# A change to a kernel

A Trainium2 kernel in Tile. Each change is traced through the code before it is run; then its result is given, and at the end why.

## The inputs

From the reference program:

~~~python
D_MODEL = 1024
BATCH = 1
SEQ = 256
DEPTH = 2
N_A_LAYERS = (DEPTH + 1) // 2
N_B_LAYERS = DEPTH - N_A_LAYERS
HEAD_DIM = 64
MEM_HEADS = 4
MEM_WIDTH = MEM_HEADS * HEAD_DIM
PRIMARY_WIDTH = D_MODEL - MEM_WIDTH
B_HEADS = PRIMARY_WIDTH // HEAD_DIM
CONV_CH = PRIMARY_WIDTH
CONV_WIDTH = 31
D_FF = 256 * ((8 * D_MODEL // 3 + 255) // 256)
MOBA_BLOCK = 256
MOBA_TOPK = 3
Q_CHUNK = 16
ROPE_THETA = 500000.0
ROPE_DIM = HEAD_DIM // 4
EPS = 1e-6
kernel_name = 'conformer_conv_moba_yoco_hybrid'
_drawn_inputs = setup_inputs
def setup_inputs(seed: int = 0) -> dict:
    key = jax.random.key(seed)
    it = iter(jax.random.split(key, 64))
    def w(shape, fan_in):
        return jax.random.normal(next(it), shape, jnp.float32) * fan_in ** -0.5
    def gain(shape):
        return 1.0 + 0.01 * jax.random.normal(next(it), shape, jnp.float32)
    def bias(shape):
        return 0.01 * jax.random.normal(next(it), shape, jnp.float32)
    x = jax.random.normal(next(it), (BATCH, SEQ, D_MODEL), jnp.float32)
    mem = jax.random.normal(next(it), (BATCH, 256, D_MODEL), jnp.float32)
    offsets = jax.random.randint(next(it), (BATCH, 1), 0, 8192, dtype=jnp.int32)
    positions = (offsets + jnp.arange(SEQ, dtype=jnp.int32)[None, :]).astype(jnp.int32)
    return {
        'x': x, 'mem': mem, 'positions': positions,
        'ffn1_norm_g': gain((DEPTH, D_MODEL)),
        'ffn1_w_gate': w((DEPTH, D_MODEL, D_FF), D_MODEL),
        'ffn1_w_up': w((DEPTH, D_MODEL, D_FF), D_MODEL),
        'ffn1_w_down': w((DEPTH, D_FF, D_MODEL), D_FF),
        'mix_norm_g': gain((DEPTH, D_MODEL)),
        'mem_norm_g': gain((DEPTH, D_MODEL)),
        'w_mem_kv': w((DEPTH, D_MODEL, 2 * MEM_WIDTH), D_MODEL),
        'mem_q_norm_g': gain((DEPTH, HEAD_DIM)),
        'mem_k_norm_g': gain((DEPTH, HEAD_DIM)),
        'w_o': w((DEPTH, PRIMARY_WIDTH + MEM_WIDTH, D_MODEL), PRIMARY_WIDTH + MEM_WIDTH),
        'ffn2_norm_g': gain((DEPTH, D_MODEL)),
        'ffn2_w_gate': w((DEPTH, D_MODEL, D_FF), D_MODEL),
        'ffn2_w_up': w((DEPTH, D_MODEL, D_FF), D_MODEL),
        'ffn2_w_down': w((DEPTH, D_FF, D_MODEL), D_FF),
        'a_w_in': w((N_A_LAYERS, D_MODEL, 2 * CONV_CH + MEM_WIDTH), D_MODEL),
        'a_dw_kernel': w((N_A_LAYERS, CONV_WIDTH, 1, CONV_CH), CONV_WIDTH),
        'a_dw_bias': bias((N_A_LAYERS, CONV_CH)),
        'a_ln_g': gain((N_A_LAYERS, CONV_CH)),
        'a_ln_b': bias((N_A_LAYERS, CONV_CH)),
        'kv_norm_g': gain((D_MODEL,)),
        'w_kv': w((D_MODEL, 2 * PRIMARY_WIDTH), D_MODEL),
        'k_norm_g': gain((HEAD_DIM,)),
        'b_w_in': w((N_B_LAYERS, D_MODEL, PRIMARY_WIDTH + MEM_WIDTH), D_MODEL),
        'b_q_norm_g': gain((N_B_LAYERS, HEAD_DIM)),
    }
def setup_inputs(seed=0):
    import zlib
    import numpy as np
    out = dict(_drawn_inputs(seed))
    spreads = {}
    factors = {'ffn1_norm_g': 8.0,
     'mix_norm_g': 8.0,
     'mem_norm_g': 8.0,
     'mem_q_norm_g': 8.0,
     'mem_k_norm_g': 8.0,
     'ffn2_norm_g': 8.0,
     'a_dw_bias': 35.936,
     'a_ln_g': 64.0,
     'a_ln_b': 64.0,
     'kv_norm_g': 34.272,
     'k_norm_g': 35.813,
     'b_q_norm_g': 38.359}
    for name, (base, spread) in spreads.items():
        noise = np.random.default_rng([zlib.crc32(name.encode()), seed]).standard_normal(out[name].shape)
        drawn = base * np.exp(spread * noise) if base else spread * noise
        out[name] = __import__('jax').numpy.asarray(drawn.astype(out[name].dtype))
    for name, factor in factors.items():
        out[name] = (out[name] * factor).astype(out[name].dtype)
    return out
~~~

## The kernel

This version passes the check below. Parts that the changes do not touch are left out, as marked.

~~~python
from contextlib import ExitStack
import numpy as np
import concourse.bass as bass
import concourse.tile as tile
from concourse import mybir
from concourse._compat import with_exitstack
F32 = mybir.dt.float32
F32R = mybir.dt.float32r
BF16 = mybir.dt.bfloat16
I32 = mybir.dt.int32
AF = mybir.ActivationFunctionType
ALU = mybir.AluOpType
AX = mybir.AxisListType
P = 128
DM = 1024
KD = DM // P
SEQ = 256
# ... lines 18 to 20 left out
HD = 64
MEM_HEADS = 4
MW = MEM_HEADS * HD
# ... lines 24 to 31 left out
EPS = 1e-6
SCALE = HD ** -0.5
CH = 2048
HC = 1024
# ... lines 36 to 84 left out
V_FFN1, V_MIX, V_MEM, V_FFN2, V_KV = 0, 16, 32, 48, 64
# ... lines 86 to 98 left out
def tile_kernel(ctx: ExitStack, tc: tile.TileContext, w, xT, memT, pos, vec, hg, const, wave, bias, taps, out):
    nc = tc.nc
    cp = ctx.enter_context(tc.tile_pool(name="cp", bufs=1))
    wp = ctx.enter_context(tc.tile_pool(name="wp", bufs=3))
    yp = ctx.enter_context(tc.tile_pool(name="yp", bufs=2))
    tp = ctx.enter_context(tc.tile_pool(name="tp", bufs=2))
    ps = ctx.enter_context(tc.tile_pool(name="ps", bufs=2, space=bass.MemoryType.PSUM))
    cst = cp.tile([P, NCONST], F32, name="cst")
    vt = cp.tile([P, NV], F32, name="vt")
    gt = cp.tile([P, NG * HD], F32, name="gt")
    pt = cp.tile([P, NT], I32, name="pt")
    x = cp.tile([P, KD, SEQ], F32, name="x")
    mT = cp.tile([P, KD, SEQ], F32, name="mT", tag="t8k")
    ident = cst[:, C_ID:C_ID + P]
    busy = cp.tile([P, 512], BF16, name="busy")
    nc.vector.memset(busy, 1.0)
    pw = ps.tile([P, 512], F32, name="pw", tag="sc", bufs=2)
    for i in range(WARM):
# ... lines 117 to 122 stand in the diff
    q = HC // 2
    for tiles, cols in ((slice(0, 1), slice(0, q)), (slice(1, 2), slice(q, HC)), (slice(2, 4), slice(HC, CH)),
                        (slice(4, KD), None)):
        nc.sync.dma_start(x[:, tiles], xT[:, tiles])
        if cols is not None:
            nc.sync.dma_start(raw0[:, cols], w[0][:, cols])
    nc.scalar.activation(warm, onec, AF.Silu)
    mhalf = cp.tile([P, 16], F32, name="mhalf")
    nc.vector.memset(mhalf, -0.5)
    state = {"chunk": 0, "half": 0, "raw": None, "order": "", "last": {}, "between": None, "made": [], "low_at": 0}
    def behind(i, other):
        tc.add_manual_dep(i.ins, other.ins.name,
                          mybir.DependencyInfo(mybir.DependencyClass.NoSync, mybir.DependencyReason.DATA),
                          reason="issue order")
    def in_order(engine, i):
        last = state["last"].get(engine)
        if engine in state["order"] and last is not None:
            behind(i, last)
        state["last"][engine] = i
# ... lines 142 to 148 left out
    def tables(func):
        behind(A(nc.scalar.activation(warm, onec, func)), state["func"])
    def mmul(*a, **k):
        return in_order("P", nc.tensor.matmul(*a, **k))
    def transp(*a, **k):
        i = in_order("P", nc.tensor.transpose(*a, **k))
        if state["between"] is not None:
            behind(i, state["between"])
            state["between"] = i
    def load_chunk(n):
        if n == 0:
            return raw0
        raw = wp.tile([P, CH], F32, name=f"raw{n}", tag="raw", bufs=3)
# ... lines 162 to 167 left out
    def half_hi():
# ... lines 169 to 172 left out
        wh = wp.tile([P, HC], F32R, name=f"wh{n}_{h}", tag="wh", bufs=4)
        wl = wp.tile([P, HC + P], F32R, name=f"wl{n}_{h}", tag="wl", bufs=4)[:, state["low_at"]:state["low_at"] + HC]
        state["chunk"], state["half"] = (n, 1) if h == 0 else (n + 1, 0)
        q = HC // 2 if n < 2 else HC
        parts = [slice(c, c + q) for c in range(0, HC, q)]
        def hi(s):
            state["act"] = nc.scalar.activation(wh[:, s], raw[:, s], AF.Copy)
            return state["act"]
        def lo(s):
            state["dve"] = nc.vector.tensor_tensor(wl[:, s], raw[:, s], wh[:, s].bitcast(F32), op=ALU.subtract)
            return state["dve"]
        return wh, wl, parts, hi, lo
    def half_chunk():
        if state["made"]:
            return state["made"].pop(0)
        wh, wl, parts, hi, lo = half_hi()
        for s in parts:
# ... lines 190 to 197 left out
    def mm3(o, wt, y, k, first, last, **kw):
        h, l = wt
        i = mmul(o, h, y[:, k, 0], start=first, stop=False, **kw)
        mmul(o, h, y[:, k, 1], start=False, stop=False, **kw)
        mmul(o, l, y[:, k, 0], start=False, stop=last, **kw)
        return i
    def mm2(o, wt, y, k, first, last, turn=None):
        h, l = wt
        a = mmul(o, h, y[:, k].rearrange("p a s -> p (a s)"), start=first, stop=False)
        if turn is not None:
            state["between"] = a
            turn()
            last_turn, state["between"] = state["between"], None
        b = mmul(o[:, :SEQ], l, y[:, k, 0], start=False, stop=last)
        if turn is not None:
            behind(b, last_turn)
# ... lines 214 to 216 left out
    def mm_group2(o, y, turns):
        for k, wt in enumerate(tiles_of(1)):
            mm2(o, wt, y, k, k == 0, k == KD - 1, turns.get(k))
    def both_halves(name, o, tag):
        c = tp.tile([P, SEQ], F32, name=name + "c", tag="cvq")
        nc.scalar.activation(c, o[:, SEQ:], AF.Copy)
        a = tp.tile([P, SEQ], F32, name=name, tag=tag)
        nc.vector.tensor_tensor(a, o[:, :SEQ], c, op=ALU.add)
        return a
    def mm3_tok(o, wh, wl, y, t, k, c, first, last):
        s = slice(t * P, (t + 1) * P)
        mmul(o, y[:, k, 0, s], wh[:, c], start=first, stop=False)
        mmul(o, y[:, k, 0, s], wl[:, c], start=False, stop=False)
        mmul(o, y[:, k, 1, s], wh[:, c], start=False, stop=last)
    def psum(name, tag="mm", bufs=4):
        return ps.tile([P, 512], F32, name=name, tag=tag, bufs=bufs)
# ... lines 233 to 236 left out
    def scaled_split(y, src, k, g, on_dve=False):
        yh, yl = y[:, :, 0], y[:, :, 1]
        if on_dve:
            h = nc.vector.tensor_scalar(yh[:, k], src, vt[:, g + k:g + k + 1], None, op0=ALU.mult)
        else:
            h = nc.scalar.activation(yh[:, k], src, AF.Copy, scale=vt[:, g + k:g + k + 1])
        return h, nc.vector.scalar_tensor_tensor(yl[:, k], src, vt[:, g + k:g + k + 1], yh[:, k].bitcast(F32),
                                                 op0=ALU.mult, op1=ALU.subtract)
    def square_sum(name, acc, src, first, adder=nc.gpsimd):
        if first:
            nc.scalar.activation(acc, src, AF.Square)
        else:
            sq = tp.tile([P, SEQ], F32, name=name, tag="sq")
            nc.scalar.activation(sq, src, AF.Square)
            adder.tensor_tensor(acc, acc, sq, op=ALU.add)
    def mean_cols(name, acc):
        pr = psum(name + "p", "aux", 2)
        for i in range(NT):
            mmul(pr[:, i:i + 1], acc[:, i * P:(i + 1) * P], onec, start=True, stop=True)
        v = tp.tile([P, NT], F32, name=name + "v", tag="rv")
        nc.vector.tensor_scalar(v, pr[:, :NT], EPS, None, op0=ALU.add)
        state["stat"] = state["last"]["P"]
        return v
    def rstd_cols(name, acc):
        v = mean_cols(name, acc)
        r = tp.tile([P, NT], F32, name=name, tag="rc", bufs=3)
        nc.gpsimd.tensor_tensor(r, v, mhalf[:, :NT], op=ALU.pow)
        return r
    def query_eps(name, v):
        e = cp.tile([P, NT], F32, name=name, tag="qe")
        nc.vector.tensor_scalar(e, v, HD * EPS, None, op0=ALU.mult)
        return e
    def bcast_rows(name, r):
        pb = psum(name + "p", "aux", 2)
        for i in range(NT):
            transp(pb[:, i * P:(i + 1) * P], r[:, i:i + 1].to_broadcast([P, P]), ident)
        state["rows"] = state["last"]["P"]
        rb = tp.tile([P, SEQ], F32, name=name, tag="rb")
        nc.vector.tensor_copy(rb, pb[:, :SEQ])
        return rb
    def new_acc(name):
        return tp.tile([P, SEQ], F32, name=name, tag="acc")
    def ffn(name, y, acc, nexts, store=False, hook=None, after=None, hook_down=None, r=None, plan=None):
        state["low_at"] = LOW_AT
        plan = plan or {}
        rows_at = [j for (j, _, _), what in plan.items() if what == "rows"]
        n = KF * 2 * SEQ
        hs = cp.tile([P, n + P], F32R, name=name + "hs", tag="hs")
        hs = hs[:, GATED_AT:GATED_AT + n].rearrange("p (k h s) -> p k h s", k=KF, h=2)
# ... lines 286 to 298 stand in the diff
            s = tp.tile([P, SEQ], F32, name=f"{name}s{j}", tag="s")
            state["func"] = nc.scalar.activation(s, g, AF.Silu)
            if store:
                nc.gpsimd.tensor_tensor(s, s, rb, op=ALU.mult)
            if callable(h):
                h = h()
            nc.vector.tensor_tensor(h, h, s, op=ALU.mult)
            nc.scalar.activation(hs[:, j, 0], h, AF.Copy)
            nc.vector.tensor_tensor(hs[:, j, 1], h, hs[:, j, 0].bitcast(F32), op=ALU.subtract)
        for j in range(KF):
            if hook and j > 1:
                with tc.issue_after(state["act"].ins), tc.issue_after(state["dve"].ins), \
                        tc.issue_after(state["sync"].ins):
                    hook(j)
            if first and j == 0:
                four = [psum(f"{name}{'gu'[i % 2]}{i // 2}") for i in range(4)]
                it = tiles_of(4)
                state["order"] = "P"
                for k in range(KD):
                    wts = [next(it) for _ in four]
                    for o, (wh, _) in zip(four, wts):
                        mmul(o, wh, y[:, k].rearrange("p a s -> p (a s)"), start=k == 0, stop=False)
                    for at in range(2):
                        for i in range(KEEP.get((k, at), 0)):
                            mmul(pw, busy[:, :P], busy, start=True, stop=True)
                        if at == 0:
                            for o, (_, wl) in zip(four, wts):
                                mmul(o[:, :SEQ], wl, y[:, k, 0], start=False, stop=k == KD - 1)
                state["order"] = ""
                acc = new_acc(name + "acc0")
                behind(nc.scalar.dma_start(cst, const), state["act"])
                sq = cp.tile([P, KD, SEQ], F32, name="sq0", tag="kv")
                for k in range(KD):
                    nc.scalar.activation(sq[:, k], x[:, k], AF.Square)
                n = KD
                while n > 1:
                    n //= 2
                    add = nc.vector.tensor_tensor(acc if n == 1 else sq[:, :n].rearrange("p k s -> p (k s)"),
                                                  sq[:, :n].rearrange("p k s -> p (k s)"),
                                                  sq[:, n:2 * n].rearrange("p k s -> p (k s)"), op=ALU.add)
                    if n == KD // 2:
                        behind(add, state["dve"])
            if first and j < 2:
                pg, pu = four[2 * j:2 * j + 2]
            else:
                at = ("sc", 2) if first and j == 2 else ()
                pg, pu = psum(f"{name}g{j}", *at), psum(f"{name}u{j}", *at)
                if j == 0:
                    wts = [list(tiles_of(1)) for _ in range(2)]
                    for ks in (range(KD - 1), (KD - 1,)):
                        for o, wt in zip((pg, pu), wts):
                            for k in ks:
                                mm2(o, wt[k], y, k, k == 0, k == KD - 1)
# ... lines 352 to 359 stand in the diff
                    halves[j] = both_halves(f"{name}gs{j}", pg, "g"), both_halves(f"{name}h{j}", pu, "h")
                continue
            if rb is None:
                rb = norm["rb"]
            halves[j] = pg, pu
            for i in sorted(halves):
                g, h = halves.pop(i)
                if i > 1 or not rows_at:
                    g, h = both_halves(f"{name}gs{i}", g, "g"), (lambda i=i, h=h: both_halves(f"{name}h{i}", h, "h"))
                gated(i, g, h, rb)
        if after:
            tables(after)
        ys = [y_tiles(f"{name}y{i}", Y_AT.get(f"{name}y{i}", 16)) for i in range(len(nexts))]
        acc = new_acc(name + "acc")
        it = tiles_of(KD * KF // 8)
        for m in range(KD):
            po = psum(f"{name}o{m}")
# ... lines 377 to 379 left out
            both_sums = m < KD - 1 or not store
# ... lines 381 to 385 left out
            if store:
                d = both_halves(f"{name}d{m}", po, "g") if both_sums else po[:, :SEQ]
                nc.vector.scalar_tensor_tensor(x[:, m], d, 0.5, x[:, m], op0=ALU.mult, op1=ALU.add)
# ... lines 389 to 391 left out
            nc.vector.scalar_tensor_tensor(d, d, 0.5, rb, op0=ALU.mult, op1=ALU.mult)
            nc.vector.tensor_tensor(x[:, m], d, x[:, m], op=ALU.add)
            for yy, g in zip(ys, nexts):
                state["ends"] = scaled_split(yy, x[:, m], m, g)
            square_sum(f"{name}q{m}", acc, x[:, m], m == 0, nc.vector if m == KD - 1 else nc.gpsimd)
        state["low_at"] = 0
        return ys, acc
    def heads_norm(name, t, n):
        sq = tp.tile([P, MW], F32, name=name + "q", tag="sq")
        nc.scalar.activation(sq[:, :n * HD], t, AF.Square)
        ms = tp.tile([P, 4], F32, name=name + "m", tag="ms")
        nc.vector.tensor_reduce(ms[:, :n], sq[:, :n * HD].rearrange("p (h d) -> p h d", d=HD), axis=AX.X, op=ALU.add)
        return ms
    def rope(name, q, cos, sin, a=None, b=None, on=lambda i: i):
        n, h = q.shape[1:3]
        if a is None:
            a = tp.tile([P, n, h, ROT], F32, name=name + "a", tag="ra")
            b = tp.tile([P, n, h, ROT], F32, name=name + "b", tag="rbb")
        def heads(table):
            return table[:, :, None, :].to_broadcast([P, n, h, table.shape[2]])
        on(nc.vector.tensor_tensor(a, q[:, :, :, :ROT], heads(cos), op=ALU.mult))
        on(nc.vector.tensor_tensor(b[:, :, :, :HALF], q[:, :, :, HALF:ROT], heads(sin[:, :, :HALF]), op=ALU.mult))
        on(nc.vector.tensor_tensor(b[:, :, :, HALF:], q[:, :, :, :HALF], heads(sin[:, :, HALF:]), op=ALU.mult))
        on(nc.vector.tensor_tensor(q[:, :, :, :ROT], a, b, op=ALU.add))
    def gain_b(g, n):
        return gt[:, None, g * HD:(g + 1) * HD].to_broadcast([P, n, HD])
    def to_heads_T(name, src, dst, pair0, t, tag="aux", scale=1.0):
        pp = psum(name, tag, 2)
        for i in range(2):
            transp(pp[:, i * P:(i + 1) * P], src[:, i * P:(i + 1) * P], ident)
        nc.scalar.activation(dst[:, pair0:pair0 + 2, t * P:(t + 1) * P],
                             pp[:, :2 * P].rearrange("p (a b) -> p a b", a=2), AF.Copy, scale=scale)
    def proj(name, y, *uses):
        os_ = [psum(f"{name}{t}") for t in range(NT)]
# ... lines 426 to 438 left out
    def keys(name, r, g, dst, pair0, rot, defer=None, gq=None):
        scale = 1.0 if gq is None else vt[:, V_QG + gq:V_QG + gq + 1]
        def use(t, o):
            tt = tp.tile([P, MW], F32, name=f"{name}t{t}", tag="tok")
            nc.scalar.activation(tt, o, AF.Copy, scale=r[:, t:t + 1])
            ms = heads_norm(f"{name}s{t}", tt, 4)
            v = tp.tile([P, 4], F32, name=f"{name}v{t}", tag="hv")
            nc.vector.tensor_scalar(v, ms, 1.0 / HD, EPS, op0=ALU.mult, op1=ALU.add)
            rk = tp.tile([P, 4], F32, name=f"{name}r{t}", tag="hr")
            nc.gpsimd.tensor_tensor(rk, v, mhalf[:, :4], op=ALU.pow)
            t3 = tt.rearrange("p (h d) -> p h d", d=HD)
            nc.vector.tensor_tensor(t3, t3, rk[:, :, None].to_broadcast([P, 4, HD]), op=ALU.mult)
            nc.gpsimd.tensor_tensor(t3, t3, gain_b(g, 4), op=ALU.mult)
# ... lines 452 to 455 left out
            if defer is None:
# ... lines 457 to 460 left out
    def values(name, r, dst, col0):
        def use(t, o):
            nc.scalar.activation(dst[:, t, col0:col0 + MW], o, AF.Copy, scale=r[:, t:t + 1])
        return use
# ... lines 465 to 476 left out
    def stepper():
        steps = {}
        def step(name):
            def add(f):
                assert name not in steps, name
                steps[name] = f
            return add
        return steps, step
    def heads_pair(step, place, pr, pTs, cat, name, qT, kT, v, pair, causal, kc, s_tag, o_tag):
# ... lines 486 to 489 left out
        nb, sm, rs = ([place(NT) for _ in range(2)] for _ in range(3))
# ... lines 491 to 555 left out
        def _():
            o = at["o"] = psum(f"{name}o", *o_tag)
            for e in range(2):
                mmul(o[hs[e], :SEQ], v[:, 0, vc[e]], pTs[e][:, :SEQ], start=True, stop=False)
            for e in range(2):
                if causal:
                    mmul(o[hs[e], P:SEQ], v[:, 1, vc[e]], pTs[e][:, SEQ:SEQ + P], start=False, stop=True)
                else:
                    mmul(o[hs[e], :SEQ], v[:, 1, vc[e]], pTs[e][:, SEQ:], start=False, stop=True)
        @step(f"{name}.hi")
        def _():
            A(nc.scalar.activation(cat()[:, kc, 0], at["o"][:, :SEQ], AF.Copy))
        @step(f"{name}.lo")
        def _():
            V(nc.vector.tensor_tensor(cat()[:, kc, 1], at["o"][:, :SEQ], cat()[:, kc, 0].bitcast(F32),
                                      op=ALU.subtract))
# ... lines 572 to 576 left out
    def mem_kv(layer, y, rm):
        kT = cp.tile([P, 2, SEQ], F32, name=f"mk{layer}", tag="mk")
        v = cp.tile([P, NT, MW], F32, name=f"mv{layer}", tag="mv")
        proj(f"mkv{layer}", y, keys(f"mk{layer}", rm, G_MK + layer, kT, 0, False, None, 2), values(f"mv{layer}", rm, v, 0))
        return kT, v
    def out_sums(name):
        o = []
        for m in range(0, KD, 2):
            po = psum(f"{name}o{m}")
            o += [po[:, :SEQ], po[:, SEQ:]]
            yield o
    def out_first(i, m):
        if m % 2:
            behind(i, state["first"])
        else:
            state["first"] = i
    def out_end(m, o, ys, acc, g, name):
        nc.vector.tensor_tensor(x[:, m], o[m], x[:, m], op=ALU.add)
        scaled_split(ys, x[:, m], m, g)
        square_sum(f"{name}q{m}", acc, x[:, m], m == 0)
    y = y_tiles("y0")
    for k in range(KD):
        scaled_split(y, x[:, k], k, V_FFN1, k % 2 == 0)
    kv0 = []
    def prepare(j):
# ... lines 602 to 609 left out
        if j == 14:
            posf = cp.tile([P, NT], F32, name="posf")
            nc.vector.tensor_copy(posf, pt)
            ang = cp.tile([P, NT, HALF], F32, name="ang")
            for i in range(NT):
                nc.vector.tensor_scalar(ang[:, i], cst[:, C_FREQ:C_FREQ + HALF], posf[:, i:i + 1], None, op0=ALU.mult)
            for shift, dst in ((0.25, cosT), (0.0, sinT)):
                kk = tp.tile([P, NT, HALF], F32, name="kk", tag="kk")
                nc.vector.tensor_scalar(kk, ang, 1.0 / TWO_PI, shift, op0=ALU.mult, op1=ALU.add)
                nc.vector.tensor_scalar(kk, kk, ROUND, ROUND, op0=ALU.add, op1=ALU.subtract)
                rr = tp.tile([P, NT, HALF], F32, name="rr", tag="rr")
                nc.vector.scalar_tensor_tensor(rr, kk, -PI_1, ang, op0=ALU.mult, op1=ALU.add)
                nc.vector.scalar_tensor_tensor(rr, kk, -PI_2, rr, op0=ALU.mult, op1=ALU.add)
                nc.vector.scalar_tensor_tensor(rr, kk, -PI_3, rr, op0=ALU.mult, op1=ALU.add)
                if shift:
                    nc.vector.tensor_scalar(rr, rr, TWO_PI / 4, None, op0=ALU.add)
# ... lines 626 to 629 left out
                else:
                    nc.vector.tensor_scalar(dst[:, :, :HALF], dst[:, :, HALF:], -1.0, None, op0=ALU.mult)
            g = gt[:, G_Q * HD:G_Q * HD + ROT]
            nc.vector.tensor_tensor(cosQ, cosT, g[:, None].to_broadcast([P, NT, ROT]), op=ALU.mult)
            for to, fr in ((slice(0, HALF), slice(HALF, ROT)), (slice(HALF, ROT), slice(0, HALF))):
                nc.vector.tensor_tensor(sinQ[:, :, to], sinT[:, :, to], g[:, None, fr].to_broadcast([P, NT, HALF]),
                                        op=ALU.mult)
# ... lines 637 to 647 left out
        macc = tp.tile([P, SEQ], F32, name="macc", tag="macc", bufs=1)
        for k in range(KD):
            square_sum(f"mq{k}", macc, mT[:, k], k == 0)
        nc.vector.tensor_scalar(vt[:, V_QG:], vt[:, V_QG:], -1.0, None, op0=ALU.mult)
        for r in (0, HD):
            nc.vector.memset(vt[r:r + ROT, V_QG + 1:V_QG + 2], -1.0)
        nc.vector.tensor_copy(rm, rstd_cols("rm_", macc))
    identb = cp.tile([P, P], BF16, name="identb")
    maskb = cp.tile([P, P], BF16, name="maskb")
    cosT = cp.tile([P, NT, ROT], F32, name="cosT")
    sinT = cp.tile([P, NT, ROT], F32, name="sinT")
    cosQ = cp.tile([P, NT, ROT], F32, name="cosQ")
    sinQ = cp.tile([P, NT, ROT], F32, name="sinQ")
    rm = cp.tile([P, NT], F32, name="rm")
    spec = cp.tile([P, NSPEC], F32, name="spec", tag="kv")
    roots = cp.tile([3 * REACH, 2 * P], F32, name="roots")
    tapw = cp.tile([3 * REACH, PW], F32, name="tapw")
    kv1t = cp.tile([P, 4 * SEQ], F32, name="kv1t")
    kv1 = (kv1t[:, :2 * SEQ].rearrange("p (a s) -> p a s", a=2),
           kv1t[:, 2 * SEQ:].rearrange("p (t c) -> p t c", t=NT))
    def spectra():
        rootr = cp.tile([3 * REACH, 2 * P], F32R, name="rootr")
        tapr = cp.tile([3 * REACH, PW], F32R, name="tapr")
        nc.scalar.activation(rootr, roots, AF.Copy)
        nc.scalar.activation(tapr, tapw, AF.Copy)
        low = slice(2 * REACH, 3 * REACH)
        nc.vector.tensor_tensor(tapr[low], tapw[low], tapr[low].bitcast(F32), op=ALU.subtract)
        for i in range(3):
            o = psum(f"spc{i}", "aux", 2)
            for at in range(512 * i, 512 * (i + 1), MW):
                which, c = at // PW, at % PW
                mmul(o[:, at % 512:at % 512 + MW], rootr[:, which * P:(which + 1) * P], tapr[:, c:c + MW],
                     start=True, stop=True)
            nc.scalar.activation(spec[:, 512 * i:512 * (i + 1)], o, AF.Copy)
    my1 = []
    def next_mem(m):
        if m == 0:
# ... lines 685 to 691 stand in the diff
    h3 = flat.rearrange("p (b c) -> p b c", b=3)
    zs = [[place(3, MW) for _ in range(2)] for _ in range(2)]
    cv = place(NT, PW)
    prs = [[place(2 * SEQ) for _ in range(2)] for _ in range(2)]
    pTs = [place(2 * SEQ) for _ in range(2)]
    qk, sq0 = place(NT, 4, HD), place(NT, 4, HD)
    pTs1 = [piece.rearrange("p t h d -> p (t h d)") for piece in (qk, sq0)]
    qms, qc = place(NT, 4), place(NT, 4)
    bn, agg = place(NT, 3, 6), place(NT, 2)
    ev, ee, rc, var, rl = (place(NT) for _ in range(5))
    qT = cp.tile([P, 2, SEQ], F32, name="q0T", tag="q0T")
    kT, v = kv0
    halves, pss, late = {}, {}, {}
    def cat():
# ... lines 706 to 708 left out
    for i in range(HEAD1):
        @step(f"hi{i}")
        def _(i=i):
# ... lines 712 to 714 left out
            if i == HEAD0 + 1:
                behind(j, state["ends"][0])
        @step(f"lo{i}")
        def _(i=i):
            for s in halves[i][2]:
                j = V(halves[i][4](s))
            if i == HEAD0:
                behind(j, state["ends"][1])
# ... lines 723 to 726 left out
    def _():
        pss["cn"] = psum("cnp", "aux", 2)
        for t in range(NT):
            mmul(pss["cn"][:, t:t + 1], acc[:, t * P:(t + 1) * P], onec, start=True, stop=True)
    @step("cv")
    def _():
        V(nc.vector.tensor_scalar(ev, pss["cn"][:, :NT], EPS, None, op0=ALU.add))
    @step("ce")
    def _():
        V(nc.vector.tensor_scalar(ee, ev, HD * EPS, None, op0=ALU.mult))
    @step("cr")
    def _():
        G(nc.gpsimd.tensor_tensor(rc, ev, mhalf[:, :NT], op=ALU.pow))
    def project(name, yy, first, ks, n):
        per = HC // n
        if ks[0] == 0:
            pss[name] = [psum(f"{name}{t}") for t in range(NT)]
        for k in ks:
            wh, wl = halves[first + k // per][:2]
# ... lines 746 to 748 left out
    def gated_group(name, g, first):
# ... lines 750 to 753 left out
        for i in range(4):
            ks = (2 * i, 2 * i + 1)
            if g == 0 and i == 3:
                for k in ks:
                    step(f"{name}.{i}{'ab'[k % 2]}")(lambda k=k: project(name, y, first, (k,), 2 * MW))
            else:
                step(f"{name}.{i}")(lambda ks=ks: project(name, y, first, ks, 2 * MW))
        for t in range(NT):
            @step(f"{name}.s{t}")
            def _(t=t):
                sg[t] = tp.tile([P, MW], F32, name=f"{name}s{t}", tag="s")
                state["func"] = A(nc.scalar.activation(sg[t], pss[name][t][:, MW:], AF.Sigmoid, scale=rc[:, t:t + 1]))
            @step(f"{name}.h{t}")
            def _(t=t):
                V(nc.vector.scalar_tensor_tensor(h3[:, t, gs], pss[name][t][:, :MW], rc[:, t:t + 1], sg[t],
                                                 op0=ALU.mult, op1=ALU.mult))
# ... lines 770 to 775 left out
        def wide(what, r, n):
            return spec[r, what + g * MW:what + (g + 1) * MW][:, None].to_broadcast([r.stop - r.start, n, MW])
        whole, low, high = slice(0, P), slice(0, BINS), slice(BINS, P)
        for b, (bs, n) in ranges.items():
            @step(f"{name}.F{b}")
            def _(b=b, bs=bs, n=n):
                pss[name + "X" + b] = psum(f"{name}X{b}", "sc", 2)
                mmul(out_of("X", b, n), spec[:, S_F:S_F + P], h3[:, bs, gs], start=True, stop=True)
            @step(f"{name}.z{b}")
            def _(b=b, bs=bs, n=n):
                X = out_of("X", b, n)
                V(nc.vector.tensor_tensor(z1[:, bs], X, wide(S_A, whole, n), op=ALU.mult))
                V(nc.vector.tensor_tensor(z2[high, bs], X[low], wide(S_B, low, n), op=ALU.mult))
                V(nc.vector.tensor_tensor(z2[low, bs], X[high], wide(S_B, high, n), op=ALU.mult))
            @step(f"{name}.y{b}")
            def _(bs=bs):
                G(nc.gpsimd.tensor_tensor(z1[:, bs], z1[:, bs], z2[:, bs], op=ALU.add))
            @step(f"{name}.I{b}")
            def _(b=b, bs=bs, n=n):
                pss[name + "O" + b] = psum(f"{name}O{b}", "aux", 2)
                mmul(out_of("O", b, n), spec[:, S_G:S_G + P], z1[:, bs], start=True, stop=True)
        @step(f"{name}.e02")
        def _():
            V(nc.vector.tensor_tensor(cv[:, :, gs], out_of("O", "02", 2), wide(S_BIAS, whole, 2), op=ALU.add))
        @step(f"{name}.e1")
        def _():
            for t, fr in ((0, 2), (1, 0)):
                r = slice(fr * REACH, (fr + 1) * REACH)
                V(nc.vector.tensor_tensor(cv[:REACH, t, gs], pss[name + "O1"][r, :MW],
                                          spec[r, S_BIAS + g * MW:S_BIAS + (g + 1) * MW], op=ALU.add))
# ... lines 806 to 809 left out
    for g, (name, first) in enumerate((("A", 0), ("B", 4), ("C", 10))):
        gated_group(name, g, first)
    for i in range(2):
        @step(f"Q.{i}")
        def _(i=i):
            if i == 0:
                pss["Q"] = psum("Q")
# ... lines 817 to 828 left out
    def _():
        V(nc.vector.tensor_reduce(qms.rearrange("p t h -> p (t h)"), sq0.rearrange("p t h d -> p (t h) d"), axis=AX.X,
                                  op=ALU.add))
        V(nc.vector.tensor_tensor(qms, qms, ee[:, :, None].to_broadcast([P, NT, 4]), op=ALU.add))
    @step("q.p")
    def _():
        G(nc.gpsimd.tensor_tensor(qc.rearrange("p t h -> p (t h)"), qms.rearrange("p t h -> p (t h)"), mhalf[:, :8],
                                  op=ALU.pow))
    @step("q.m")
    def _():
        for t in range(NT):
            V(nc.vector.tensor_tensor(qk[:, t], pss["Q"][:, t * MW:(t + 1) * MW].rearrange("p (h d) -> p h d", d=HD),
                                      qc[:, t, :, None].to_broadcast([P, 4, HD]), op=ALU.mult))
    @step("q.T")
    def _():
        pss["qT"] = psum("qT", "aux", 2)
# ... lines 845 to 849 left out
    def _():
        A(nc.scalar.activation(qT.rearrange("p a s -> p (a s)"), pss["qT"], AF.Copy))
# ... lines 852 to 857 left out
    for t in range(NT):
        @step(f"K.t{t}")
        def _(t=t):
            tok[t] = tp.tile([P, MW], F32, name=f"mk1t{t}", tag="tok")
            A(nc.scalar.activation(tok[t], pss["M"][t][:, :MW], AF.Copy, scale=rm[:, t:t + 1]))
        @step(f"K.v{t}")
        def _(t=t):
            A(nc.scalar.activation(kv1[1][:, t], pss["M"][t][:, MW:], AF.Copy, scale=rm[:, t:t + 1]))
        @step(f"K.s{t}")
        def _(t=t):
            hv[t] = tp.tile([P, MW], F32, name=f"mk1q{t}", tag="sq")
            A(nc.scalar.activation(hv[t], tok[t], AF.Square))
        @step(f"K.r{t}")
        def _(t=t):
            ms = tp.tile([P, 4], F32, name=f"mk1m{t}", tag="ms")
            V(nc.vector.tensor_reduce(ms, hv[t].rearrange("p (h d) -> p h d", d=HD), axis=AX.X, op=ALU.add))
            hv[t] = tp.tile([P, 4], F32, name=f"mk1v{t}", tag="hv")
            V(nc.vector.tensor_scalar(hv[t], ms, 1.0 / HD, EPS, op0=ALU.mult, op1=ALU.add))
        @step(f"K.p{t}")
        def _(t=t):
            rk = tp.tile([P, 4], F32, name=f"mk1r{t}", tag="hr")
            G(nc.gpsimd.tensor_tensor(rk, hv[t], mhalf[:, :4], op=ALU.pow))
            hv[t] = rk
        @step(f"K.m{t}")
        def _(t=t):
            t3 = tok[t].rearrange("p (h d) -> p h d", d=HD)
            V(nc.vector.tensor_tensor(t3, t3, hv[t][:, :, None].to_broadcast([P, 4, HD]), op=ALU.mult))
        @step(f"K.g{t}")
        def _(t=t):
            t3 = tok[t].rearrange("p (h d) -> p h d", d=HD)
            G(nc.gpsimd.tensor_tensor(t3, t3, gain_b(G_MK + 1, 4), op=ALU.mult))
    @step("K.T")
    def _():
        pss["KT"] = psum("mk1p", "aux", 2)
# ... lines 892 to 895 left out
    def _():
        A(nc.scalar.activation(kv1t[:, :2 * SEQ], pss["KT"], AF.Copy, scale=vt[:, V_QG:V_QG + 1]))
# ... lines 898 to 904 left out
    def _():
        for t in range(NT):
            V(nc.vector.bn_aggr(agg[:, t], bn[:, t].rearrange("p g s -> p (g s)")))
        V(nc.vector.tensor_scalar(var, agg[:, :, 1], EPS, None, op0=ALU.add))
    @step("L.r")
    def _():
        G(nc.gpsimd.tensor_tensor(rl, var, mhalf[:, :NT], op=ALU.pow))
    for t in range(NT):
        @step(f"L.z{t}")
        def _(t=t):
            V(nc.vector.tensor_scalar(cv[:, t], cv[:, t], agg[:, t, 0:1], rl[:, t:t + 1], op0=ALU.subtract,
                                      op1=ALU.mult))
    for i in range(CC // 2):
        @step(f"L.T{i}")
        def _(i=i):
            pss["L", i] = psum(f"lt{i}", *(("sc", 2) if i % 2 else ("aux", 2)))
# ... lines 921 to 924 left out
    for c in range(CC):
# ... lines 926 to 931 left out
        def _(c=c):
            A(nc.scalar.activation(cat()[:, c, 0], flat[:, c * SEQ:(c + 1) * SEQ], AF.Copy))
        @step(f"c{c}.l")
        def _(c=c):
            V(nc.vector.tensor_tensor(cat()[:, c, 1], flat[:, c * SEQ:(c + 1) * SEQ], cat()[:, c, 0].bitcast(F32),
                                      op=ALU.subtract))
    def rows(i, k):
# ... lines 939 to 945 left out
            if opens:
                out_first(j, m)
    for i, k in enumerate((CC, CC + 1, 0, 1, 2)):
        step(f"o.{k}")(lambda i=i, k=k: rows(18 + i, k))
    state["order"] = "PVAG"
    for name in MIX0:
        steps[name]()
    state["order"] = ""
    o, cat = late["o"], late["cat"]
    ys = y_tiles("oay")
    acc = new_acc("oaacc")
    it = tiles_of(CC - FIRST_CAT)
    for m in range(KD):
        for k in range(FIRST_CAT, CC):
# ... lines 960 to 966 stand in the diff
    rkv = rstd_cols("rkv", acc)
    turns = []
    kuse = [keys(f"sk{i}", rkv, G_K, kTs, 2 * i, True, turns if i == 2 else None, 1) for i in range(3)]
    vuse = [values(f"sv{i}", rkv, vs, i * MW) for i in range(3)]
    proj("kv0", ykv, kuse[0], kuse[1])
    proj("kv1", ykv, kuse[2], vuse[0])
    proj("kv2", ykv, vuse[1], vuse[2])
    (y,), acc = ffn("c", y, acc, (V_MIX + KD,), after=AF.Exp, r=rkv,
                    plan={(2 + i, "g", 4): turn for i, turn in enumerate(turns)})
    qT = cp.tile([P, KD, SEQ], F32, name="q1T", tag="t8k")
    cat = y_tiles("cat1")
    ys = y_tiles("oby")
    place = room_of(cp.tile([P, KF * 2 * SEQ], F32, name="room", tag="hs"))
    steps, step = stepper()
    halves = {}
    for i in range(20):
        @step(f"hi{i}")
        def _(i=i):
# ... lines 985 to 989 left out
            if i == 4:
                behind(j, state["ends"][0])
# ... lines 992 to 994 left out
        def _(i=i):
            for s in halves[i][2]:
                j = V(halves[i][4](s))
            if i == 3:
                behind(j, state["ends"][1])
    eps = place(NT)
    @step("rq")
    def _():
        steps["rq_sum"] = psum("rqp", "aux", 2)
        for t in range(NT):
            mmul(steps["rq_sum"][:, t:t + 1], acc[:, t * P:(t + 1) * P], onec, start=True, stop=True)
    @step("re")
    def _():
        V(nc.vector.tensor_scalar(eps, steps["rq_sum"][:, :NT], EPS, HD * EPS, op0=ALU.add, op1=ALU.mult))
    def queries1(name, u, pair0, rot):
        q = place(NT, 4, HD)
        sq, ms, c = place(NT, 4, HD), place(NT, 4), place(NT, 4)
        at = {}
        if not rot:
            state["free"] = [piece.rearrange("p t h d -> p (t h d)") for piece in (q, sq)]
        def product(half, t):
            wh, wl = halves[2 * u + half][:2]
            o = at["o"][:, t * MW:(t + 1) * MW]
            for i in range(KD // 2):
                k = half * KD // 2 + i
                s, cols = slice(t * P, (t + 1) * P), slice(i * MW, (i + 1) * MW)
                j = mmul(o, y[:, k, 0, s], wh[:, cols], start=k == 0 and t == 0, stop=False, skip_group_check=True)
                if k == 0 and t == 0:
                    at["first"] = j
                elif k == 0:
                    behind(j, at["first"])
                mmul(o, y[:, k, 0, s], wl[:, cols], start=False, stop=False, skip_group_check=True)
                mmul(o, y[:, k, 1, s], wh[:, cols], start=False, stop=k == KD - 1, skip_group_check=True)
        @step(f"{name}.a")
        def _():
            at["o"] = psum(f"{name}J")
            for t in range(NT):
                product(0, t)
        for t in range(NT):
# ... lines 1034 to 1038 left out
            @step(f"{name}.sq{t}")
            def _(t=t):
                A(nc.scalar.activation(sq[:, t], o3(t), AF.Square))
            @step(f"{name}.rd{t}")
            def _(t=t):
                V(nc.vector.tensor_reduce(ms[:, t], sq[:, t], axis=AX.X, op=ALU.add))
                V(nc.vector.tensor_scalar(ms[:, t], ms[:, t], eps[:, t:t + 1], None, op0=ALU.add))
            @step(f"{name}.pw{t}")
            def _(t=t):
                G(nc.gpsimd.tensor_tensor(c[:, t], ms[:, t], mhalf[:, :4], op=ALU.pow))
            @step(f"{name}.sc{t}")
            def _(t=t):
                V(nc.vector.tensor_tensor(q[:, t], o3(t), c[:, t, :, None].to_broadcast([P, 4, HD]), op=ALU.mult))
# ... lines 1052 to 1057 left out
        def _():
            at["T"] = psum(f"{name}T", "aux", 2)
# ... lines 1060 to 1064 left out
        def _():
            A(nc.scalar.activation(qT[:, pair0:pair0 + 2].rearrange("p a s -> p (a s)"), at["T"], AF.Copy))
# ... lines 1067 to 1069 left out
    def _():
        A(nc.scalar.activation(warm, onec, AF.Silu))
# ... lines 1072 to 1074 left out
    def output(mp):
        at = {}
        def product(h, i):
            wh, wl = halves[8 + 4 * h + mp][:2]
            for j, k in enumerate(OUT_KS[4 * h:4 * h + 4]):
                s = slice((i * 4 + j) * P, (i * 4 + j + 1) * P)
                opens = h == 0 and j == 0
                first = mm3(at["o"][:, i * SEQ:(i + 1) * SEQ], (wh[:, s], wl[:, s]), cat, k, opens and i == 0,
                            h == 1 and j == 3, skip_group_check=True)
                if opens and i == 0:
                    at["first"] = first
                elif opens:
                    behind(first, at["first"])
        @step(f"x{mp}.0")
        def _():
            at["o"] = psum(f"obo{mp}")
            for i in range(2):
                product(0, i)
        for i in range(2):
# ... lines 1094 to 1098 left out
            def _(m=m, i=i):
                V(nc.vector.tensor_tensor(x[:, m], at["o"][:, i * SEQ:(i + 1) * SEQ], x[:, m], op=ALU.add))
            gm = vt[:, V_FFN2 + KD + m:V_FFN2 + KD + m + 1]
            @step(f"e{m}.h")
            def _(m=m, gm=gm):
                A(nc.scalar.activation(ys[:, m, 0], x[:, m], AF.Copy, scale=gm))
            @step(f"e{m}.l")
            def _(m=m, gm=gm):
                V(nc.vector.scalar_tensor_tensor(ys[:, m, 1], x[:, m], gm, ys[:, m, 0].bitcast(F32), op0=ALU.mult,
                                                 op1=ALU.subtract))
# ... lines 1109 to 1112 left out
            def _(m=m):
                seen.append(m)
                if len(seen) > 1:
                    G(nc.gpsimd.tensor_tensor(sums, squares[:, seen[0]] if len(seen) == 2 else sums, squares[:, m],
                                              op=ALU.add))
    kT, v = kv1
    for u, name in enumerate(("mq", "b0", "b1", "b2")):
        queries1(name, u, NPAIR if u == 0 else 2 * (u - 1), u > 0)
    for i in range(2):
        heads_pair(step, place, prs[i], state["free"] if i else pTs, lambda: cat, f"m{i}", qT[:, NPAIR:], kT, v, i, False, CC + i,
                   ("mm", 4) if i else ("sc", 2), ())
    for i in range(NPAIR):
        heads_pair(step, place, prs[i % 2], state["free"] if i % 2 else pTs, lambda: cat, f"a{i}", qT, kTs, vs, i, True, i,
                   ("mm", 4) if i % 2 else ("sc", 2), ("aux", 2) if i >= NPAIR - 2 else ())
    for mp in range(KD // 2):
        output(mp)
    state["order"] = "PVAG"
    for name in MIX1:
# ... lines 1131 to 1137 stand in the diff
    def a_tiles(m, ks, ncol):
        return m.reshape(ks, P, ncol, P).transpose(1, 2, 0, 3)
    def chunks(t):
        t = t.reshape(P, -1, CH)
        parts.append(t.transpose(1, 0, 2))
    def pair(m0, m1, n):
        a, b = a_tiles(m0, KD, n), a_tiles(m1, KD, n)
        chunks(np_.stack([a, b], axis=2))
    def blocks(m, n):
        return m.reshape(KD, P, m.shape[1] // n, n).transpose(1, 2, 0, 3)
    def cols(m, n=NB):
        chunks(blocks(m, n))
    def out_w(m, early=0):
# ... lines 1151 to 1157 left out
    def ffn_kv(which, layer, memory):
        pair(d[f"{which}_w_gate"][layer], d[f"{which}_w_up"][layer], KF)
        if memory:
            up = parts.pop()
            cols(d["w_mem_kv"][layer])
            kv = parts.pop()
            parts.append(np_.concatenate([up[:MEM_AT], kv, up[MEM_AT:]], axis=0))
        chunks(a_tiles(d[f"{which}_w_down"][layer], KF, KD))
    ffn_kv("ffn1", 0, True)
    head = parts[0][:2].reshape(2, P, 2, KD, P).transpose(1, 3, 0, 2, 4).reshape(P, 2, CH)
    parts[0] = np_.concatenate([head.transpose(1, 0, 2), parts[0][2:]], axis=0)
# ... lines 1169 to 1185 left out
    return np_.ascontiguousarray(np_.concatenate(parts, axis=0))
def _pack_vectors(np_, d):
    def c(v):
        return v.reshape(-1, P).T
    parts = []
    for n in ("ffn1_norm_g", "mix_norm_g", "mem_norm_g", "ffn2_norm_g"):
        parts += [c(d[n][0]), c(d[n][1])]
    parts.append(c(d["kv_norm_g"]))
    parts += [c(d["a_ln_g"][0]), c(d["a_ln_b"][0])]
    parts.append(np_.tile(np_.stack([d["mem_q_norm_g"][1], d["b_q_norm_g"][0], d["mem_q_norm_g"][0]], axis=1), (2, 1)))
    return np_.ascontiguousarray(np_.concatenate(parts, axis=1))
# ... lines 1197 to 1203 left out
def _waves(np_):
# ... lines 1205 to 1215 left out
    first = np_.concatenate([one, re, ny, re], axis=1)
    other = np_.concatenate([zero, im, zero, -im], axis=1)
    roots = np_.concatenate([first, other], axis=1)
# ... lines 1219 to 1228 left out
def kernel(**inputs):
    import concourse.bacc as bacc
    from concourse.bass_utils import run_bass_kernel_spmd
    d = {k: np.asarray(v) for k, v in inputs.items()}
# ... lines 1233 to 1248 left out
    args = [nc.dram_tensor(f"in_{n}", a.shape, mybir.dt.from_np(a.dtype), kind="ExternalInput").ap()
            for n, a in arrays.items()]
# ... lines 1251 to 1253 left out
    r = run_bass_kernel_spmd(nc, [{f"in_{n}": a for n, a in arrays.items()}], core_ids=[0])
    got = r.results[0]["out"]
    return np.ascontiguousarray(got.reshape(DM, SEQ).T)[None]
~~~

## The check

Each version is built for the chip and then run in the instruction-level simulator with its race detector on. The run must end, and the outputs must be finite and agree with the reference within bounds. A version can fail by a data race, a semaphore race, a deadlock, NaN or inf, wrong values, a read of memory that it has not written, or a refusal by the build. The simulator fills memory that was never written with NaN and refuses most reads of bytes that still belong to an earlier tile. Tile gives a tile its slot at its first write; tiles of one tag take their slots in the order in which the code first writes them, while other ready work may be reordered; a deadlock over slots is found when the kernel is built.

## Change 1, to the kernel above

~~~diff
--- before.py
+++ after.py
@@ -117,6 +117,8 @@
         nc.tensor.matmul(pw, busy[:, :P], busy, start=True, stop=True)
     onec = cp.tile([P, 1], F32, name="onec")
     nc.vector.memset(onec, 1.0 / DM)
+    onef = cp.tile([P, P], F32R, name="onef")
+    nc.gpsimd.tensor_copy(onef, onec.to_broadcast([P, P]))
     warm = cp.tile([P, 1], F32, name="warm")
     nc.scalar.dma_start(vt[:, :V_LG], vec[:, :V_LG])
     raw0 = wp.tile([P, CH], F32, name="raw0", tag="raw", bufs=3)
@@ -286,13 +288,26 @@
         first = acc is None
         rb = None if r is None else bcast_rows(name + "nb", r)
         halves = {}
-        norm = {"r": r}
-        def mean():
-            norm["r"] = rstd_cols(name + "nr", acc)
+        norm = {}
+        def parts():
+            a = tp.tile([P, 2, SEQ], F32R, name=name + "ap", tag="ap", bufs=1)
+            nc.scalar.activation(a[:, 0], acc, AF.Copy)
+            nc.vector.tensor_tensor(a[:, 1], acc, a[:, 0].bitcast(F32), op=ALU.subtract)
+            norm["parts"] = a
         def rows():
-            norm["rb"] = bcast_rows(name + "nb", norm["r"])
+            pb = psum(name + "nbp", "aux", 2)
+            for i in range(2):
+                j = mmul(pb[:, :SEQ], onef, norm["parts"][:, i], start=i == 0, stop=i == 1)
+                if state["between"] is not None:
+                    behind(j, state["between"])
+                    state["between"] = j
+            state["rows"] = state["last"]["P"]
+            v = tp.tile([P, SEQ], F32, name=name + "nv", tag="sq")
+            nc.vector.tensor_scalar(v, pb[:, :SEQ], EPS, None, op0=ALU.add)
+            norm["rb"] = tp.tile([P, SEQ], F32, name=name + "nb", tag="rb")
+            nc.gpsimd.tensor_tensor(norm["rb"], v, mhalf[:, :1].to_broadcast([P, SEQ]), op=ALU.pow)
         def planned(j, which):
-            return {k: {"mean": mean, "rows": rows}.get(what, what) for (jj, w_, k), what in plan.items()
+            return {k: rows if what == "rows" else what for (jj, w_, k), what in plan.items()
                     if (jj, w_) == (j, which)}
         def gated(j, g, h, rb):
             nc.vector.tensor_tensor(g, g, rb, op=ALU.mult)
@@ -352,8 +367,8 @@
                 else:
                     mm_group2(pg, y, planned(j, "g"))
                     mm_group2(pu, y, planned(j, "u"))
-            if j == 0 and "mean" not in plan.values() and r is None:
-                mean()
+            if j == (1 if first else 0) and r is None:
+                parts()
             if rb is None and j < rows_at[0]:
                 halves[j] = pg, pu
                 if j < 2:
@@ -685,7 +700,7 @@
             my1.append(y_tiles("my1", 0))
         scaled_split(my1[0], mT[:, m], m, V_MEM + KD)
     (y,), acc = ffn("a", y, None, (V_MIX,), hook=prepare, after=AF.Sigmoid, hook_down=next_mem,
-                    plan={(2, "u", 1): "mean", (3, "g", 3): "rows"})
+                    plan={(2, "u", 7): "rows"})
     place = room_of(cp.tile([P, KF * 2 * SEQ], F32, name="hc", tag="hs"))
     steps, step = stepper()
     flat = place(3 * PW)
@@ -960,7 +975,7 @@
             mm3(o[m], next(it), cat, k, False, k == CC - 1, skip_group_check=True)
         out_end(m, o, ys, acc, V_FFN2, "oa")
     y = ys
-    (ykv, y), acc = ffn("b", y, acc, (V_KV, V_FFN1 + KD), plan={(2, "g", 5): "rows"})
+    (ykv, y), acc = ffn("b", y, acc, (V_KV, V_FFN1 + KD), plan={(2, "g", 0): "rows"})
     kvs = cp.tile([P, 2 * NPAIR * SEQ], F32, name="kvs", tag="kv")
     kTs = kvs[:, :NPAIR * SEQ].rearrange("p (a s) -> p a s", a=NPAIR)
     vs = kvs[:, NPAIR * SEQ:].rearrange("p (t c) -> p t c", t=NT)
@@ -1131,7 +1146,7 @@
         steps[name]()
     state["order"] = ""
     y, acc = ys, sums
-    ffn("d", y, acc, (), store=True, plan={(2, "g", 4): "rows"})
+    ffn("d", y, acc, (), store=True, plan={(2, "g", 0): "rows"})
     assert state["chunk"] * CH * P == w.shape[0] * CH * P, state
 def _pack_weights(np_, d):
     parts = []
~~~

### Trace

1. The diff in order, without judgement.
   - Setup: new `onef`, [128,128] F32R (512 bytes a partition) in `cp`, written by GpSimd from `onec`.
   - `ffn`: `mean` goes. `parts` writes `a`, [128,2,256] F32R (2 KiB, tag "ap", one buffer). `rows` now runs two matmuls into an "aux" bank, a DVE add into tag "sq", and a GpSimd pow into tag "rb".
   - `planned`: only the word "rows" is mapped.
   - Loop: `parts()` is called at j = 1 for the first ffn, j = 0 for others without `r`.
   - Plans: "a" has rows at (2,"u",7); "b" and "d" at (2,"g",0).

2. `onef`. `nc.vector.memset(onec, 1.0 / DM)` precedes `nc.gpsimd.tensor_copy(onef, onec.to_broadcast([P, P]))`, so the source is written under that name. Source and output are both in SBUF, which GpSimd reaches; there is no PSUM operand. Does rounding to F32R alter the value? 1/1024 is a power of two and survives any mantissa cut. Tile's tracking orders the DVE write, the GpSimd read and the later PE read.

3. `parts`, arithmetic. `a[:, 0]` is acc rounded to F32R by ScalarE; `a[:, 1]` is acc minus that, on DVE with `.bitcast(F32)`. These are the operand types of `hi` and `lo` for the weights. Both DVE inputs start at partition 0, so the quadrant hazard does not arise. The pair sums to acc up to a second rounding of the residue. No half of `a` is read unwritten: `rows` reads i = 0 and i = 1, both filled.

4. Which acc does `parts` read? It closes over ffn's local `acc`. In "a" this is None at entry; at j = 0 `acc = new_acc(name + "acc0")` is bound and the tree over sq ends with `acc if n == 1`. The call at j = 1 therefore sees the filled tile. In "b" it is `oaacc`, complete after out_end m = 7; in "d" it is `sums`. The later `acc = new_acc(name + "acc")` comes after the j loop. In "c", `r` is given, so `parts` is skipped and `rb` comes from `bcast_rows`; its plan holds functions, returned unchanged as `what`.

5. `rows`, arithmetic. The matmul computes `onef.T @ a[:, i]`: for each of 128 output partitions, the sum over 128 partitions of acc/1024. The total of hi and lo is the mean square, already replicated to all rows. EPS is added and the power −0.5 taken. That equals the old path of `mean_cols`, pow and transposed broadcast. `mhalf` is memset to −0.5 before any ffn, and `[:, :1]` is broadcast to [128,256]. GpSimd reads v and mhalf, both SBUF; PSUM is read only by DVE.

6. Accumulation bits. The two matmuls write `pb[:, :SEQ]` with start at i = 0 and stop at i = 1. The open group of pg or pu sits in another PSUM tile, thus another bank. The Trainium skill's PSUM page says a first_mm clears bits only in its own bank and quadrants, so interrupting the open group loses nothing there. MATMULs complete in program order. The explicit `behind` chain orders a, first, second, then `b`.

7. Does the turn protocol still work without `transp`? In `mm2`, `state["between"] = a`, then `turn()`, then `last_turn` is read. The loop sets `state["between"] = j` twice, so last_turn is the second ones matmul and `behind(b, last_turn)` orders the closing product. Trip (2,"u",7) of "a" has k = 7: a with stop False, the two matmuls, then b with stop True. Trip (2,"g",0) has a with start True, then the two matmuls, then b with stop False. All edges point forward; there is no cycle.

8. Loop control. rows_at is [2] in all three. j = 0 and 1: `rb is None and j < 2`, so both_halves puts them in SBUF tags "g" and "h", two slots each. j = 2: the test fails, `rb = norm["rb"]` exists because a turn of j = 2 made it, and `halves[2] = pg, pu`. The loop runs i = 0, 1, 2; i = 2 calls both_halves only after gated(0) and gated(1) are written, so the third "g" waits on a slot whose reader is already in program. j = 3 onward holds one entry. Last, j = 21, likewise.

9. Can PE wait for ever on `parts`? It needs acc only. In "b", acc comes from the previous phase; in "a", from squares of x. Neither depends on j = 2 products. PSUM: "mm" has four slots; j = 0 and 1 are evacuated by both_halves, which need no rb. In "a", j = 2 takes two "sc" slots, and pw's last matmul is in j = 0. One "aux" slot is needed by pb, freed by the DVE add. The old plan took two aux tiles.

10. Tags "sq" and "rb". v is [128,256] F32, the tag's common size. Earlier "sq" tiles are freed by GpSimd adds that acc itself needs, so v cannot be blocked by its own consumer. "rb" has two slots; an older rb is freed by multiplies of a finished ffn. "ap" with one buffer is reused by "b" after the matmuls of "a".

11. Does `hs` overwrite acc in "d"? Where `sums` lives is left out. Even if it sits in the "room" tile of tag "hs", the first write to ffn's hs is in gated(0), after `rows` and hence after `parts` in the code; the release waits for both readers of acc. No cycle: `parts` does not need hs.

12. Removed definitions. `mean` set `state["stat"]` through `mean_cols`; no printed line reads it, and its readers, if any, are in left-out lines. `state["rows"]` is still set, in "a" at j = 2 instead of 3, hence earlier than before. `rstd_cols` and `bcast_rows` remain for rm, rkv and "c".

13. Space. Growth is 2.5 KiB a partition. The total cannot be formed, since `y_tiles`, NCONST and other sizes are left out. The large visible tiles (hs about 44.5 KiB, raw 24, wl 18, wh 16, y sets of 16) make the pool well filled, so this stays a residual risk.

14. Weighing. No fault follows from the printed lines. The riskiest new access is the PE read of `norm["parts"]` in the middle of an open product group; it is closed by the `parts()` call at j = 0 or 1 before the j = 2 turn and by the `behind(j, state["between"])` edges. Unseen readers of "stat" and the space total remain. The forecast is a pass.

Verdict before the run: it passes the check (chance of passing: 77 in 100).

### Result

The version passed the check. It also gave the right result on a Trainium2 chip.

## Why change 1 passed

A near version produced NaN or inf:

~~~text
NonfiniteError: ds0_8240 has 16276 nonfinite elements, 49.67041015625%
~~~

From that version to this one:

~~~diff
--- before.py
+++ after.py
@@ -303,6 +303,8 @@
                     state["between"] = j
             state["rows"] = state["last"]["P"]
+            v = tp.tile([P, SEQ], F32, name=name + "nv", tag="sq")
+            nc.vector.tensor_scalar(v, pb[:, :SEQ], EPS, None, op0=ALU.add)
             norm["rb"] = tp.tile([P, SEQ], F32, name=name + "nb", tag="rb")
-            nc.vector.tensor_scalar(norm["rb"], pb[:, :SEQ], EPS, -0.5, op0=ALU.add, op1=ALU.mult)
+            nc.gpsimd.tensor_tensor(norm["rb"], v, mhalf[:, :1].to_broadcast([P, SEQ]), op=ALU.pow)
         def planned(j, which):
             return {k: rows if what == "rows" else what for (jj, w_, k), what in plan.items()
@@ -699,5 +701,5 @@
         scaled_split(my1[0], mT[:, m], m, V_MEM + KD)
     (y,), acc = ffn("a", y, None, (V_MIX,), hook=prepare, after=AF.Sigmoid, hook_down=next_mem,
-                    plan={(3, "g", 3): "rows"})
+                    plan={(2, "u", 7): "rows"})
     place = room_of(cp.tile([P, KF * 2 * SEQ], F32, name="hc", tag="hs"))
     steps, step = stepper()
@@ -974,5 +976,5 @@
         out_end(m, o, ys, acc, V_FFN2, "oa")
     y = ys
-    (ykv, y), acc = ffn("b", y, acc, (V_KV, V_FFN1 + KD), plan={(2, "g", 5): "rows"})
+    (ykv, y), acc = ffn("b", y, acc, (V_KV, V_FFN1 + KD), plan={(2, "g", 0): "rows"})
     kvs = cp.tile([P, 2 * NPAIR * SEQ], F32, name="kvs", tag="kv")
     kTs = kvs[:, :NPAIR * SEQ].rearrange("p (a s) -> p a s", a=NPAIR)
@@ -1145,5 +1147,5 @@
     state["order"] = ""
     y, acc = ys, sums
-    ffn("d", y, acc, (), store=True, plan={(2, "g", 4): "rows"})
+    ffn("d", y, acc, (), store=True, plan={(2, "g", 0): "rows"})
     assert state["chunk"] * CH * P == w.shape[0] * CH * P, state
 def _pack_weights(np_, d):
~~~

`rows` must give every element (mean square + EPS) to the power −0.5. It could most easily have broken in its last two instructions: a DVE add into `v`, then `nc.gpsimd.tensor_tensor(norm["rb"], v, mhalf[:, :1].to_broadcast([P, SEQ]), op=ALU.pow)`. `mhalf` is memset to −0.5, `v` is written in full just before, and both lie in SBUF, which Pool can reach.

The near version wrote `op0=ALU.add, op1=ALU.mult` with −0.5. That makes `rb` minus half the mean square: negative, and growing with the input instead of shrinking. `gated` multiplies by it, and the non-store branch multiplies by it again when it updates `x`. Likely the residual therefore grows in ffn "a" and "b" ("c" takes its `rb` from `rstd_cols`), until products with `rb` in ffn "d" overflow. The message counts 16276 nonfinite elements; that is 49.67 percent of 32768, one [128,256] tile. The name `ds0` is that of `s` in `gated` for ffn "d" at j = 0, the Silu output that is then multiplied by `rb`. The message names no instruction, so the overflow path is inferred.

The plan entries also differ, but the kernel before change 1 passed with "rows" at those same places.

The deciding rule comes from the code: a normalisation needs the inverse root. The pass also bears out that two matmuls may interrupt an open product group, since they use another bank.

The trace in hindsight. Step 5 decided it: "EPS is added and the power −0.5 taken"; the near version added EPS but lacked the power.

Step 10 is false in "Earlier "sq" tiles are freed by GpSimd adds that acc itself needs". In "a" the acc comes from `sq0`, tag "kv"; the "sq" tiles of the `square_sum` calls in `prepare`, written after `v`, feed `macc`. `K.s` tiles in "sq" are read by a DVE `tensor_reduce`. In "d" the acc is `sums`, added up from `squares`, while the "sq" tiles of "c" feed the acc of "c", the last of them through a DVE add. In "b" the sentence holds for the `oaq` tiles, which feed `oaacc`. An "sq" slot here is freed by its own tile's readers, and no printed reader of an earlier tile waits for `v`.

Step 13's "y sets of 16" rests on the left-out `y_tiles`; the result settles that the space suffices. Step 12's doubt about readers of "stat" and step 11's about `sums` rested on left-out lines and caused no failure.

To carry over. When a normalisation is rebuilt from other instructions, check that the new operations still compute the same function, here the power −0.5 and not a multiply by −0.5, and that every operand of the power is written before it.
